# A change to a kernel

A Trainium2 kernel in Tile. Each change is traced through the code before it is run; then its result is given, and at the end why.

## The reference

~~~python
import numpy as np
def setup_inputs():
    B, S, N, D = (16, 4096, 2048, 512)
    return {'x': np.random.randn(B, S, D).astype(np.float32), 'indices': np.sort(np.stack([np.random.choice(S, N, replace=False) for _ in range(B)]), axis=1).astype(np.int64), 'w': np.random.randn(D, D).astype(np.float32)}
def reference(x, indices, w):
    B, S, D = x.shape
    N = indices.shape[1]
    b_idx = np.arange(B)[:, None]
    gathered = x[b_idx, indices, :].copy()
    cs = np.cumsum(gathered, axis=1)
    return np.matmul(cs, w).astype(np.float32)
import numpy as _np_drawn
_drawn = setup_inputs
def setup_inputs():
    _np_drawn.random.seed(137565180)
    return _drawn()
~~~

## The kernel

This version passes the check below.

~~~python
from contextlib import ExitStack
import concourse.bass as bass
import concourse.tile as tile
from concourse import bass_utils, mybir
from concourse._compat import with_exitstack
P = 128
FP32 = mybir.dt.float32
FP16 = mybir.dt.float16
U32 = mybir.dt.uint32
class Lane:
    def __init__(self, eng):
        self.eng = eng
        self.seen = {}
    def need(self, sem, value):
        if value > 0 and self.seen.get(sem.num, 0) < value:
            self.eng.wait_ge(sem, value)
            self.seen[sem.num] = value
@with_exitstack
def kernel_body(
    ctx: ExitStack,
    tc: tile.TileContext,
    x: bass.AP,
    indices: bass.AP,
    w: bass.AP,
    out: bass.AP,
):
    nc = tc.nc
    B, S, D = x.shape
    N = indices.shape[1]
    R = 2
    Q = P // R
    DC = D // P
    NT = N // P
    T = B * NT
    G = T // R
    GB = NT // R
    KI = T // P
    FIRST = R
    NG = 16
    NH = 4
    NA = 4
    NB = 2
    NC = 4
    NO = 8
    LOOP = 4
    AH = 2
    assert D == 512 and N % (R * P) == 0 and T % P == 0
    x_flat = x.rearrange("b s d -> (b s) d")
    const = ctx.enter_context(tc.tile_pool(name="const", bufs=1))
    ps = ctx.enter_context(tc.tile_pool(name="ps", bufs=1, space=bass.MemoryType.PSUM))
    idx_first = const.tile([P, FIRST, 2], U32)
    idx64 = const.tile([P, KI, 2 * P], U32)
    idxf = const.tile([P, KI, P], FP32)
    idxg = const.tile([P, KI, P], U32)
    w32 = const.tile([P, DC, D], FP32)
    w16 = const.tile([P, DC, D], FP16)
    ut = const.tile([P, R, Q], FP16)
    ident = const.tile([P, P], FP32)
    g32 = [const.tile([P, R, D], FP32, name=f"g32_{i}") for i in range(NG // R)]
    g16 = [const.tile([P, R, D], FP16, name=f"g16_{i}") for i in range(NH)]
    cst = [const.tile([P, DC, R, P], FP16, name=f"cst{i}") for i in range(NC)]
    ob = [const.tile([P, R, D], FP32, name=f"ob{i}") for i in range(NO)]
    pa = [ps.tile([P, DC, R, Q], FP32, name=f"pa{i}") for i in range(NA)]
    pb = [ps.tile([P, R, D], FP32, name=f"pb{i}") for i in range(NB)]
    ctx.enter_context(tc.tile_critical(no_gpsimd_drain=True))
    def sem(name):
        return tc.alloc_semaphore(name)
    s_first, s_w, s_ut, s_wc, s_if, s_pt, s_prep = (
        sem(f"s_{n}") for n in ("first", "w", "ut", "wc", "if", "pt", "prep")
    )
    s_idx = [sem(f"s_idx{k}") for k in range(KI)]
    s_g = [sem(f"s_g{i}") for i in range(NG)]
    s_o = [sem(f"s_o{i}") for i in range(NO)]
    s_c = sem("s_c")
    s_a = sem("s_a")
    s_d = sem("s_d")
    s_b = sem("s_b")
    s_e = sem("s_e")
    pool, pe, dve, act, sp = (
        Lane(e) for e in (nc.gpsimd, nc.tensor, nc.vector, nc.scalar, nc.sync)
    )
    def gather(t):
        g, r = divmod(t, R)
        pool.need(s_c, g + 1 - NG // R)
        if t < FIRST:
            pool.need(s_first, 16)
            ap = idx_first[:, t, 0:1]
        else:
            pool.need(s_prep, t // P + 1)
            ap = idxg[:, t // P, t % P : t % P + 1]
        nc.gpsimd.indirect_dma_start(
            out=g32[g % (NG // R)][:, r, :],
            out_offset=None,
            in_=x_flat,
            in_offset=bass.IndirectOffsetOnAxis(ap=ap, axis=0),
            element_offset=(t // NT) * S * D,
        ).then_inc(s_g[t % NG], 16)
    def cast(g):
        for t in range(R * g, R * g + R):
            act.need(s_g[t % NG], 16 * (t // NG + 1))
        act.need(s_a, R * (g - NH + 1))
        nc.scalar.copy(out=g16[g % NH][:], in_=g32[g % (NG // R)][:]).then_inc(s_c, 1)
    def sums(t, first=0):
        g, r = divmod(t, R)
        if isinstance(first, int):
            pe.need(s_c, g + 1)
            pe.need(s_ut, 4)
            pe.need(s_d, t - NA + 1)
        elif r == 0:
            nc.tensor.wait_ge(s_c, first + (g + 1))
        for c in range(DC):
            mm = nc.tensor.matmul(
                out=pa[t % NA][:, c],
                lhsT=g16[g % NH][:, r, c * P : (c + 1) * P],
                rhs=ut[:],
                start=(c == 0),
                stop=(c == DC - 1),
            )
        mm.then_inc(s_a, 1)
    def carry(t):
        g, r = divmod(t, R)
        dve.need(s_b, R * (g - NC + 1))
        dve.need(s_a, t + 1)
        dst = cst[g % NC][:, :, :, r * Q : (r + 1) * Q]
        if t % NT == 0:
            nc.vector.tensor_copy(out=dst, in_=pa[t % NA][:]).then_inc(s_d, 1)
            return
        e = (r - 1) % R
        last = cst[(t - 1) // R % NC][:, :, R - 1, e * Q + Q - 1 : e * Q + Q]
        dve.need(s_d, t)
        nc.vector.tensor_tensor(
            out=dst,
            in0=pa[t % NA][:],
            in1=last.unsqueeze(2).broadcast_to([P, DC, R, Q]),
            op=mybir.AluOpType.add,
        ).then_inc(s_d, 1)
    def project(g, j, first=0):
        if isinstance(first, int):
            pe.need(s_wc, 1)
            pe.need(s_d, R * (g + 1))
            pe.need(s_e, g - NB + 1)
        elif j == 0:
            nc.tensor.wait_ge(s_d, R * first + R * (g + 1))
            nc.tensor.wait_ge(s_e, first + (g - NB + 1))
        for c in range(DC):
            mm = nc.tensor.matmul(
                out=pb[g % NB][:, j],
                lhsT=cst[g % NC][:, c, j, :],
                rhs=w16[:, c, :],
                start=(c == 0),
                stop=(c == DC - 1),
            )
        mm.then_inc(s_b, 1)
    def drain(g):
        act.need(s_o[g % NO], 16 * (g // NO))
        act.need(s_b, R * (g + 1))
        nc.scalar.copy(out=ob[g % NO][:], in_=pb[g % NB][:]).then_inc(s_e, 1)
    def store(g):
        b, h = divmod(g, GB)
        dst = out[b, h * R * P : (h + 1) * R * P, :].rearrange("(p j) d -> p j d", j=R)
        sp.need(s_e, g + 1)
        nc.sync.dma_start(out=dst, in_=ob[g % NO][:]).then_inc(s_o[g % NO], 16)
    with nc.allow_non_contiguous_dma(reason="a few indices, one per partition"):
        nc.sync.dma_start(
            out=idx_first[:],
            in_=indices[0, 0 : FIRST * P].bitcast(U32).rearrange("(t p w) -> p t w", p=P, w=2),
        ).then_inc(s_first, 16)
    idx_rows = indices.bitcast(U32).rearrange("b (t q) -> (b t) q", q=2 * P)
    for k in range(KI):
        nc.sync.dma_start(
            out=idx64[:, k, :], in_=idx_rows[k * P : (k + 1) * P, :]
        ).then_inc(s_idx[k], 16)
    nc.sync.dma_start(out=w32[:], in_=w.rearrange("(c p) d -> p c d", p=P)).then_inc(s_w, 16)
    for g in range(G):
        store(g)
    for g in range(G - NO, G):
        sp.need(s_o[g % NO], 16 * (g // NO + 1))
    nc.gpsimd.memset(ident[:], 1.0).then_inc(s_ut, 1)
    nc.gpsimd.memset(ut[:], 1.0).then_inc(s_ut, 1)
    pool.need(s_ut, 2)
    nc.gpsimd.affine_select(
        out=ident[:],
        in_=ident[:],
        compare_op=mybir.AluOpType.is_equal,
        fill=0.0,
        base=0,
        pattern=[[-1, P]],
        channel_multiplier=1,
    ).then_inc(s_ut, 1)
    nc.gpsimd.affine_select(
        out=ut[:],
        in_=ut[:],
        compare_op=mybir.AluOpType.is_ge,
        fill=0.0,
        base=0,
        pattern=[[1, R], [R, Q]],
        channel_multiplier=-1,
    ).then_inc(s_ut, 1)
    for t in range(T):
        gather(t)
    nc.gpsimd.drain()
    for k in range(KI):
        dve.need(s_idx[k], 16)
        nc.vector.tensor_copy(out=idxf[:, k, :], in_=idx64[:, k, 0::2]).then_inc(s_if, 1)
    for k in range(KI):
        pe.need(s_ut, 3)
        pe.need(s_if, k + 1)
        nc.tensor.transpose(
            out=pb[k % NB][:, 0, :P], in_=idxf[:, k, :], identity=ident[:]
        ).then_inc(s_pt, 1)
    for k in range(KI):
        dve.need(s_pt, k + 1)
        nc.vector.tensor_copy(out=idxg[:, k, :], in_=pb[k % NB][:, 0, :P]).then_inc(s_prep, 1)
    for t in range(T):
        carry(t)
    def step(g, first=0):
        for j in range(R):
            project(g, j, first)
            if not isinstance(first, int) or g + AH < G:
                sums(R * (g + AH) + j, first)
    for t in range(R * AH):
        sums(t)
    pe.need(s_prep, KI)
    for g in range(LOOP):
        step(g)
    with nc.tensor.Fori(LOOP, G - LOOP, LOOP) as first:
        for g in range(LOOP):
            step(g, first)
    for g in range(G - LOOP, G):
        step(g)
    cast(0)
    act.need(s_w, 16)
    nc.scalar.copy(out=w16[:], in_=w32[:]).then_inc(s_wc, 1)
    for g in range(1, AH + 1):
        cast(g)
    for g in range(G):
        if g + AH + 1 < G:
            cast(g + AH + 1)
        drain(g)
_INS = ['x', 'indices', 'w']
_OUTS = [((16, 2048, 512), 'float32')]
def kernel(**inputs):
    import numpy as _np
    import concourse.bacc as _bacc
    import concourse.tile as _tile
    from concourse import mybir as _mybir
    from concourse.bass_utils import run_bass_kernel_spmd as _run
    nc = _bacc.Bacc("TRN2", target_bir_lowering=False, num_devices=1)
    arrays, args = {}, []
    for name in _INS:
        a = _np.ascontiguousarray(inputs[name])
        if a.dtype.kind in "iu":
            a = a.astype(_np.int64)
        arrays[f"in_{name}_dram"] = a
        args.append(nc.dram_tensor(f"in_{name}_dram", a.shape, _mybir.dt.from_np(a.dtype), kind="ExternalInput").ap())
    for i, (shape, dtype) in enumerate(_OUTS):
        dt = _mybir.dt.from_np(_np.dtype(dtype))
        args.append(nc.dram_tensor(f"out_{i}_dram", shape, dt, kind="ExternalOutput").ap())
    with _tile.TileContext(nc) as tc:
        kernel_body(tc, *args)
    r = _run(nc, [arrays], core_ids=[0])
    got = tuple(r.results[0][f"out_{i}_dram"] for i in range(len(_OUTS)))
    return got[0]
~~~

## The check

Each version is built for the chip and then run in the instruction-level simulator with its race detector on. The run must end, and the outputs must be finite and agree with the reference within bounds. A version can fail by a data race, a semaphore race, a deadlock, NaN or inf, wrong values, a read of memory that it has not written, or a refusal by the build. The simulator fills memory that was never written with NaN and refuses most reads of bytes that still belong to an earlier tile. Tile gives a tile its slot at its first write; tiles of one tag take their slots in the order in which the code first writes them, while other ready work may be reordered; a deadlock over slots is found when the kernel is built. The race detector takes semaphore waits and drains, with what follows from them, as order. Queue order serves between TensorE's matmuls and transposes, except in the row-tile case below; on another engine it does not order a compute instruction's write after an earlier compute instruction's read, whatever the distance. It also counts as data races, when nothing orders them, two engines on one PSUM bank and 32-partition quadrant, reads included; two matmuls from different row tiles of one tiling mode into one bank and quadrant; and two Pool instructions in which different Q7 cores both read or both write the same 16 partitions, the cores being counted from each operand's start partition. A wait on an engine's compute instruction covers its earlier compute instructions. Most reads of SBUF or PSUM bytes last written under another tensor's name are refused, padding included.

## Change 1, to the kernel above

~~~diff
--- before.py
+++ after.py
@@ -35,7 +35,7 @@
     G = T // R
     GB = NT // R
     KI = T // P
-    FIRST = R
+    FIRST = 2 * R
     NG = 16
     NH = 4
     NA = 4
@@ -56,6 +56,8 @@
     w16 = const.tile([P, DC, D], FP16)
     ut = const.tile([P, R, Q], FP16)
     ident = const.tile([P, P], FP32)
+    zeros = const.tile([P, D], FP16)
+    spare = const.tile([P, 1], FP16)
     g32 = [const.tile([P, R, D], FP32, name=f"g32_{i}") for i in range(NG // R)]
     g16 = [const.tile([P, R, D], FP16, name=f"g16_{i}") for i in range(NH)]
     cst = [const.tile([P, DC, R, P], FP16, name=f"cst{i}") for i in range(NC)]
@@ -65,10 +67,13 @@
     ctx.enter_context(tc.tile_critical(no_gpsimd_drain=True))
     def sem(name):
         return tc.alloc_semaphore(name)
-    s_first, s_w, s_ut, s_wc, s_if, s_pt, s_prep = (
-        sem(f"s_{n}") for n in ("first", "w", "ut", "wc", "if", "pt", "prep")
+    s_z, s_ut, s_wc, s_if, s_pt, s_prep, s_c0, s_c1, s_e1 = (
+        sem(f"s_{n}") for n in ("z", "ut", "wc", "if", "pt", "prep", "c0", "c1", "e1")
     )
+    s_first = [sem(f"s_first{k}") for k in range(2)]
+    s_w = [sem(f"s_w{c}") for c in range(DC)]
     s_idx = [sem(f"s_idx{k}") for k in range(KI)]
+    s_ol = [sem(f"s_ol{j}") for j in range(R)]
     s_g = [sem(f"s_g{i}") for i in range(NG)]
     s_o = [sem(f"s_o{i}") for i in range(NO)]
     s_c = sem("s_c")
@@ -81,9 +86,11 @@
     )
     def gather(t):
         g, r = divmod(t, R)
-        pool.need(s_c, g + 1 - NG // R)
+        if g >= NG // R:
+            pool.need(s_c0, R)
+            pool.need(s_c, g - NG // R)
         if t < FIRST:
-            pool.need(s_first, 16)
+            pool.need(s_first[g], 16)
             ap = idx_first[:, t, 0:1]
         else:
             pool.need(s_prep, t // P + 1)
@@ -100,14 +107,22 @@
             act.need(s_g[t % NG], 16 * (t // NG + 1))
         act.need(s_a, R * (g - NH + 1))
         nc.scalar.copy(out=g16[g % NH][:], in_=g32[g % (NG // R)][:]).then_inc(s_c, 1)
+    def cast_tile(t, done):
+        g, r = divmod(t, R)
+        act.need(s_g[t % NG], 16 * (t // NG + 1))
+        act.need(s_a, R * (g - NH + 1))
+        nc.scalar.copy(out=g16[g % NH][:, r], in_=g32[g % (NG // R)][:, r]).then_inc(done, 1)
     def sums(t, first=0):
         g, r = divmod(t, R)
         if isinstance(first, int):
-            pe.need(s_c, g + 1)
+            if g in (0, G - 1):
+                pe.need(s_c1 if g else s_c0, r + 1)
+            else:
+                pe.need(s_c, g)
             pe.need(s_ut, 4)
             pe.need(s_d, t - NA + 1)
         elif r == 0:
-            nc.tensor.wait_ge(s_c, first + (g + 1))
+            nc.tensor.wait_ge(s_c, first + g)
         for c in range(DC):
             mm = nc.tensor.matmul(
                 out=pa[t % NA][:, c],
@@ -136,7 +151,7 @@
         ).then_inc(s_d, 1)
     def project(g, j, first=0):
         if isinstance(first, int):
-            pe.need(s_wc, 1)
+            pe.need(s_wc, DC)
             pe.need(s_d, R * (g + 1))
             pe.need(s_e, g - NB + 1)
         elif j == 0:
@@ -160,21 +175,40 @@
         dst = out[b, h * R * P : (h + 1) * R * P, :].rearrange("(p j) d -> p j d", j=R)
         sp.need(s_e, g + 1)
         nc.sync.dma_start(out=dst, in_=ob[g % NO][:]).then_inc(s_o[g % NO], 16)
+    def drain_last(j, lane, copy):
+        g = G - 1
+        lane.need(s_o[g % NO], 16 * (g // NO))
+        lane.need(s_b, R * g + j + 1)
+        copy(out=ob[g % NO][:, j], in_=pb[g % NB][:, j]).then_inc(s_e1, 1)
+    def store_last():
+        b, h = divmod(G - 1, GB)
+        dst = out[b, h * R * P : (h + 1) * R * P, :].rearrange("(p j) d -> p j d", j=R)
+        for j in range(R):
+            sp.need(s_e1, j + 1)
+            nc.sync.dma_start(out=dst[:, j], in_=ob[(G - 1) % NO][:, j]).then_inc(s_ol[j], 16)
     with nc.allow_non_contiguous_dma(reason="a few indices, one per partition"):
-        nc.sync.dma_start(
-            out=idx_first[:],
-            in_=indices[0, 0 : FIRST * P].bitcast(U32).rearrange("(t p w) -> p t w", p=P, w=2),
-        ).then_inc(s_first, 16)
+        for k, eng in enumerate((nc.sync, nc.scalar)):
+            t = k * R
+            eng.dma_start(
+                out=idx_first[:, t : t + R, :],
+                in_=indices[0, t * P : (t + R) * P]
+                .bitcast(U32)
+                .rearrange("(t p w) -> p t w", p=P, w=2),
+            ).then_inc(s_first[k], 16)
     idx_rows = indices.bitcast(U32).rearrange("b (t q) -> (b t) q", q=2 * P)
     for k in range(KI):
         nc.sync.dma_start(
             out=idx64[:, k, :], in_=idx_rows[k * P : (k + 1) * P, :]
         ).then_inc(s_idx[k], 16)
-    nc.sync.dma_start(out=w32[:], in_=w.rearrange("(c p) d -> p c d", p=P)).then_inc(s_w, 16)
-    for g in range(G):
+    for c in range(DC):
+        nc.sync.dma_start(out=w32[:, c, :], in_=w[c * P : (c + 1) * P, :]).then_inc(s_w[c], 16)
+    for g in range(G - 1):
         store(g)
-    for g in range(G - NO, G):
+    store_last()
+    for g in range(G - NO, G - 1):
         sp.need(s_o[g % NO], 16 * (g // NO + 1))
+    for j in range(R):
+        sp.need(s_ol[j], 16)
     nc.gpsimd.memset(ident[:], 1.0).then_inc(s_ut, 1)
     nc.gpsimd.memset(ut[:], 1.0).then_inc(s_ut, 1)
     pool.need(s_ut, 2)
@@ -199,44 +233,78 @@
     for t in range(T):
         gather(t)
     nc.gpsimd.drain()
+    def busy(n):
+        pe.need(s_z, 1)
+        for _ in range(n):
+            nc.tensor.matmul(
+                out=pb[NB - 1][:, R - 1], lhsT=zeros[:, :P], rhs=zeros[:], start=True, stop=True
+            )
+    nc.vector.memset(zeros[:], 0.0).then_inc(s_z, 1)
     for k in range(KI):
         dve.need(s_idx[k], 16)
         nc.vector.tensor_copy(out=idxf[:, k, :], in_=idx64[:, k, 0::2]).then_inc(s_if, 1)
+    busy(9)
     for k in range(KI):
         pe.need(s_ut, 3)
         pe.need(s_if, k + 1)
         nc.tensor.transpose(
             out=pb[k % NB][:, 0, :P], in_=idxf[:, k, :], identity=ident[:]
         ).then_inc(s_pt, 1)
+    busy(10)
     for k in range(KI):
         dve.need(s_pt, k + 1)
         nc.vector.tensor_copy(out=idxg[:, k, :], in_=pb[k % NB][:, 0, :P]).then_inc(s_prep, 1)
+    for c in range(DC // 2, DC):
+        dve.need(s_w[c], 16)
+        nc.vector.tensor_copy(out=w16[:, c, :], in_=w32[:, c, :]).then_inc(s_wc, 1)
     for t in range(T):
         carry(t)
+    drain_last(0, dve, nc.vector.tensor_copy)
     def step(g, first=0):
         for j in range(R):
             project(g, j, first)
             if not isinstance(first, int) or g + AH < G:
                 sums(R * (g + AH) + j, first)
-    for t in range(R * AH):
+    for t in range(R):
         sums(t)
     pe.need(s_prep, KI)
-    for g in range(LOOP):
+    for j in range(R):
+        project(0, j)
+        sums(R + j)
+    for t in range(2 * R, R * (AH + 1)):
+        sums(t)
+    for g in range(1, LOOP):
         step(g)
     with nc.tensor.Fori(LOOP, G - LOOP, LOOP) as first:
         for g in range(LOOP):
             step(g, first)
-    for g in range(G - LOOP, G):
+    for g in range(G - LOOP, G - AH - 1):
         step(g)
-    cast(0)
-    act.need(s_w, 16)
-    nc.scalar.copy(out=w16[:], in_=w32[:]).then_inc(s_wc, 1)
+    project(G - 3, 0)
+    project(G - 3, 1)
+    sums(T - 2)
+    project(G - 2, 0)
+    sums(T - 1)
+    project(G - 2, 1)
+    project(G - 1, 0)
+    project(G - 1, 1)
+    act.need(s_z, 1)
+    nc.scalar.copy(out=spare[:], in_=zeros[:, :1])
+    for c in range(DC // 2):
+        act.need(s_w[c], 16)
+        nc.scalar.copy(out=w16[:, c, :], in_=w32[:, c, :]).then_inc(s_wc, 1)
+    for t in range(R):
+        cast_tile(t, s_c0)
     for g in range(1, AH + 1):
         cast(g)
-    for g in range(G):
-        if g + AH + 1 < G:
+    for g in range(G - 1):
+        if g + AH + 1 < G - 1:
             cast(g + AH + 1)
+        elif g + AH + 1 == G - 1:
+            for t in range(T - R, T):
+                cast_tile(t, s_c1)
         drain(g)
+    drain_last(1, act, nc.scalar.copy)
 _INS = ['x', 'indices', 'w']
 _OUTS = [((16, 2048, 512), 'float32')]
 def kernel(**inputs):
~~~

### Trace

1. The diff, in order.
- FIRST goes from 2 to 4, so `idx_first` is [128,4,2]. `zeros` and `spare` are new SBUF tiles.
- Semaphores: `s_first` and `s_w` become lists; `s_z`, `s_c0`, `s_c1`, `s_e1`, `s_ol` are new.
- `gather` takes new waits; `cast_tile` is new; `sums` waits are re-based; `project` waits `s_wc` at DC.
- `drain_last` and `store_last` are new for group 127, touching `ob[7]` and `pb[1]`.
- Index and w loads are split. `busy` matmuls write `pb[1][:, 1]`. DVE takes half of the w cast.
- The PE order changes at the head and the tail, and so does the ACT order.

2. Constants: T = 256, G = 128, KI = 2, GB = 8, NG//R = 8. `pa` is 4 tiles of 4*2*64*4 = 2048 bytes, 4 banks; each `pb` tile is 2*512*4 = 4096 bytes, 2 banks, 4 in all. PSUM stays at 8 banks. The SBUF growth is about 1 KiB per partition, which is small.

3. Do the index loads still cover the gathers? SP loads `idx_first[:, 0:2, :]` to `s_first[0]`, ACT loads columns 2:4 to `s_first[1]`. Source: 256 int64 = 512 U32 = 2*128*2, which fits. Gathers 0 and 1 wait `s_first[0]`, gathers 2 and 3 `s_first[1]`, each at 16, one DMA per semaphore. Gather 4 waits `s_prep` 1. Covered.

4. Is the re-based `s_c` off by one? `cast_tile` for 0 and 1 raises `s_c0` to 2; `cast(g)` for g = 1..126 leaves `s_c` = g; tiles 254 and 255 raise `s_c1`. `gather` in group 8 waits `s_c0` 2 and `s_c` 0 (no wait), reusing `g32[0]`, read only by the group 0 casts. Group 9 waits `s_c` 1, which is cast(1). Group 127 waits 119. `sums` in group 1 waits `s_c` 1. In the loop, first = 4, g = 0: `wait_ge(s_c, first + g)` with the inner group 2 gives 6, the real group. At first = 120, g = 3 it is 125, the real group. Group 126 waits 126. The count agrees.

5. Does `cast_tile` overwrite a live `g16`? For group 127 it waits `s_a` at 2*124 = 248, so sums of group 123, the earlier user of `g16[3]`, are done. Its `s_g` wait is 16*16 = 256 on semaphores 14 and 15, the sixteenth gather on each. Safe.

6. Do the `busy` matmuls collide in PSUM? They wait `s_z`, set by the DVE memset of `zeros`, so the operand is written. They write only `pb[1][:, 1]`, one bank, while DVE reads `pb[k % NB][:, 0, :P]`, other banks. The PSUM page of the Trainium skill says accesses to different banks run clean. The next writer of that bank is project(1,1) on PE itself with start=True, and ACT reads it only after `s_b` 4. The ACT copy into `spare` waits `s_z`. No conflict.

7. Does the new head order hang or clobber? PE: sums 0 and 1 (`s_c0` 1, 2), `s_prep` 2, project(0,0), sums(2), project(0,1), sums(3), sums(4), sums(5). project(0) waits `s_wc` 4 and `s_d` 2. `s_wc` gets two increments from ACT and two from DVE, and the only threshold is all four, so no subset can meet it. DVE makes its w copies before carry(0), and they wait only SP loads. ACT casts w, then tiles 0 and 1, then groups 1 and 2. sums(4) waits `s_d` 1, already covered by 2. project(0,0) overwrites `pb[0][:, 0]` after `s_prep` 2. All progress.

8. The tail on PE: step(124) does project(124) and sums 252, 253. Then project(125), sums(254) (`s_c1` 1, `s_d` 251), project(126,0) (`s_d` 254, `s_e` 125), sums(255) (`s_c1` 2, `s_d` 252), project(126,1), project(127,0) (`s_d` 256, `s_e` 126), project(127,1). ACT issues casts 254 and 255 at g = 124, then drains 124, 125, 126. drain(125) makes `s_e` 126. No cycle.

9. The last drain in PSUM: DVE after carry(255) waits `s_o[7]` 240 and `s_b` 255, and copies `pb[1][:, 0]`. ACT waits `s_b` 256 and copies `pb[1][:, 1]`. project(127,1) writes the second bank while DVE reads the first. Different banks, and `ob[7]` was freed by store(119), 15*16 = 240. Fine here.

10. Who can meet the store's waits? Both copies end in `.then_inc(s_e1, 1)`. One is on DVE by `drain_last(0, dve, nc.vector.tensor_copy)`, the other on ACT by `drain_last(1, act, nc.scalar.copy)`. `store_last` does `sp.need(s_e1, j + 1)`: for j = 0 it waits 1 and then reads `ob[7][:, 0]`, the DVE half. Is the DVE increment forced to come first? DVE starts after `s_b` 255, ACT after `s_b` 256. PE's project(127,1) waits `s_wc`, `s_d` 256 and `s_e` 126, none of which follows the DVE drain. ACT waits on nothing that DVE posts after its copy. So ACT's copy may finish first, raise `s_e1` to 1, and release the DMA of half 0 before DVE has written it. Starting one matmul group earlier is timing, not order. The wait at 1 can be met by either increment.

11. Remaining: SP's final waits are `s_o` 0..6 at 256 and `s_ol` 16 each, all reachable. `dst[:, j]` keeps rows p*2+j, matching the `cst` column layout. Values are as before.

12. Weighing: everything else closes. The one fault is `s_e1`, raised by two unordered engines and waited on at the intermediate value 1. This holds on every schedule as a missing order, and its consequence is an unordered read of `ob[7][:, 0]`. Values would probably come out right, since DVE starts earlier, but the detector should object to the wait itself. The forecast is a semaphore race at the last store, ahead of the data race that it implies.

Verdict before the run: it fails with a semaphore race (chance of passing: 6 in 100).

### Result

The version failed with a semaphore race.

~~~text
SemaphoreRace: Activation (I-3344) increments semaphore 108:s_e1 from 1 to 2 and is not ordered after SP (I-366)'s wait for it >= 1, which can be met by DVE (I-2192) (incremented it to 1) and also by this update: on hardware the wait may pass after either.
~~~

## Trying a fix

Step 10 already found this fault. In the message, DVE (I-2192) is `drain_last(0, ...)`, Activation (I-3344) is `drain_last(1, ...)`, and SP (I-366) is the `s_e1` wait for `j = 0`. A repair must give each half its own semaphore.

~~~diff
--- before.py
+++ after.py
@@ -68,7 +68,8 @@
     def sem(name):
         return tc.alloc_semaphore(name)
-    s_z, s_ut, s_wc, s_if, s_pt, s_prep, s_c0, s_c1, s_e1 = (
-        sem(f"s_{n}") for n in ("z", "ut", "wc", "if", "pt", "prep", "c0", "c1", "e1")
+    s_z, s_ut, s_wc, s_if, s_pt, s_prep, s_c0, s_c1 = (
+        sem(f"s_{n}") for n in ("z", "ut", "wc", "if", "pt", "prep", "c0", "c1")
     )
+    s_e1 = [sem(f"s_e1{j}") for j in range(R)]
     s_first = [sem(f"s_first{k}") for k in range(2)]
     s_w = [sem(f"s_w{c}") for c in range(DC)]
@@ -180,10 +181,10 @@
         lane.need(s_o[g % NO], 16 * (g // NO))
         lane.need(s_b, R * g + j + 1)
-        copy(out=ob[g % NO][:, j], in_=pb[g % NB][:, j]).then_inc(s_e1, 1)
+        copy(out=ob[g % NO][:, j], in_=pb[g % NB][:, j]).then_inc(s_e1[j], 1)
     def store_last():
         b, h = divmod(G - 1, GB)
         dst = out[b, h * R * P : (h + 1) * R * P, :].rearrange("(p j) d -> p j d", j=R)
         for j in range(R):
-            sp.need(s_e1, j + 1)
+            sp.need(s_e1[j], 1)
             nc.sync.dma_start(out=dst[:, j], in_=ob[(G - 1) % NO][:, j]).then_inc(s_ol[j], 16)
     with nc.allow_non_contiguous_dma(reason="a few indices, one per partition"):
~~~

`s_e1[0]` is raised only by the DVE copy and `s_e1[1]` only by the ACT copy, so each wait at 1 has one possible source and orders that half's DMA after its write. One more semaphore is allocated, and no wait gains a cycle. The other mixed counter, `s_wc`, is waited on only at its full total. What remains is a fault elsewhere that the first message hid; the head, tail and bank accesses show none, so a pass is likely. Chance of passing: 93 in 100.

The patched version passed the check.

The run confirms the cause and shows that the first message hid no second fault that the check finds; the patched version was not run on a chip. The patch cures the fault at the price of one more semaphore and gives up nothing of the change: half 0 can still be stored before half 1 is drained. Waiting for `s_e1` at 2 before both stores would also mend it, but would lose that overlap; so a semaphore for each half is one repair, not one that the fault forces, as "must" above has it.

## Why change 1 failed

The rule, from the message: a wait races with an increment that can also meet it, when that increment is ordered neither after the wait nor after the increments that the wait counted. Before the change each group was drained by one ACT copy into `s_e`, so a single engine raised that counter in queue order.

The output could be wrong on hardware (not run): the Trainium skill's architecture page says engines synchronise only through semaphores, and if ACT finished first the DMA could store `ob[7][:, 0]` still holding group 119's rows.

The trace in hindsight. Step 10 decided it and holds, as do its recounts: `R * g + j + 1` gives 255 and 256, and project(127,1) waits `s_d` 256 and `s_e` 126, neither of which follows DVE's drain. Step 7 rightly clears `s_wc`, which also has two producers: its one threshold is all four increments. The pass of the patched version, which keeps the re-based `s_c`, the `busy` matmuls, the reordered head and tail and the split PSUM drain, shows that the check finds no fault in these. The data race that step 12 infers is not in the message.

To carry over. When a change splits one engine's work between two engines that increment the same semaphore, check each wait below the full count: unless each increment that it does not count and that can also meet it is ordered after the wait or after the increments that it counts, it cannot tell which half is done.
